# A change to a kernel

A Trainium2 kernel in raw Bass. Each change is traced through the code before it is run; then its result is given, and at the end why.

## The inputs

From the reference program:

~~~python
D_MODEL = 1024
BATCH = 1
SEQ = 512
DEPTH = 1
PLE_DIM = 256
D_FF = 2816
EPS = 1e-6
ATT_HEADS = 8
ATT_HEAD_DIM = 64
KV_LATENT = 128
IDX_HEADS = 8
IDX_HEAD_DIM = 64
TOPK_MAX = 256
Q_BLOCK = 128
ATT_SCALE = ATT_HEAD_DIM ** -0.5
IDX_W_SCALE = (IDX_HEADS ** -0.5) * (IDX_HEAD_DIM ** -0.5)
REL_BUCKETS = 32
REL_MAX_DIST = 128
HG_HEADS = 4
HG_KEY_DIM = 128
HG_VAL_DIM = 128
CHUNK = 64
ATT_WIDTH = ATT_HEADS * ATT_HEAD_DIM
IDX_Q_WIDTH = IDX_HEADS * IDX_HEAD_DIM
HG_KW = HG_HEADS * HG_KEY_DIM
HG_VW = HG_HEADS * HG_VAL_DIM
IN_SPLITS = (ATT_WIDTH, KV_LATENT, IDX_Q_WIDTH, IDX_HEAD_DIM, IDX_HEADS, HG_KW, HG_KW, HG_VW, HG_VW, D_MODEL, D_MODEL)
N_IN = sum(IN_SPLITS)
DEPTH_2 = 2
N_A_LAYERS = max(1, DEPTH_2 // 2)
N_B_LAYERS = DEPTH_2 - N_A_LAYERS
DIFF_HEADS = 8
DIFF_QK_DIM = 64
DIFF_V_DIM = 2 * DIFF_QK_DIM
T5_BUCKETS = 32
T5_MAX_DISTANCE = 128
MLA_HEADS = 16
MLA_QK_NOPE = 128
MLA_QK_ROPE = 64
MLA_V_DIM = 128
MLA_Q_LORA = 512
MLA_KV_LORA = 256
def setup_inputs(seed=0):
    out = dict(first_inputs(seed))
    for name, value in second_inputs(seed + 1).items():
        if name != "x":
            out[name + "_2"] = value
    return out
def setup_inputs(seed=0):
    import zlib
    import numpy as np
    out = dict(_drawn_inputs(seed))
    spreads = {}
    factors = {'rel_bias': 3.484,
     'kv_norm_g': 3.183,
     'b_gate': 8.0,
     'ffn2_post_g': 3.53,
     'ple_pre_g': 4.658,
     'a_q_norm_2': 2.97,
     'a_k_norm_2': 2.817,
     'a_lam_q2_2': 4.08,
     'a_lam_k2_2': 8.0,
     'a_sub_norm_2': 2.758,
     'kv_norm_2': 8.0,
     'ckv_norm_2': 7.652,
     'k_nope_norm_2': 8.0,
     'k_pe_norm_2': 8.0,
     'b_cq_norm_2': 8.0,
     'b_q_nope_norm_2': 8.0,
     'b_q_pe_norm_2': 8.0,
     'ffn_conv_b_2': 5.044,
     'ple_norm_2': 8.0}
    for name, (base, spread) in spreads.items():
        noise = np.random.default_rng([zlib.crc32(name.encode()), seed]).standard_normal(out[name].shape)
        drawn = base * np.exp(spread * noise) if base else spread * noise
        out[name] = __import__('jax').numpy.asarray(drawn.astype(out[name].dtype))
    for name, factor in factors.items():
        out[name] = (out[name] * factor).astype(out[name].dtype)
    return out
~~~

## The kernel

This version passes the check below. Parts that the changes do not touch are left out, as marked.

~~~python
import itertools
import math
from contextlib import ExitStack
import numpy as np
import concourse.bass as bass
from concourse import mybir
F32 = mybir.dt.float32
F32R = mybir.dt.float32r
BF16 = mybir.dt.bfloat16
I32 = mybir.dt.int32
U8 = mybir.dt.uint8
ALU = mybir.AluOpType
# ... lines 13 to 18 left out
KD = D // P
# ... lines 20 to 33 left out
HEADS = 8
# ... lines 35 to 45 left out
class Events:
    def __init__(self, totals, rounds, events):
        self.order = {n: list(keys) for n, keys in events.items()}
# ... lines 49 to 52 left out
    def at(self, name, key=0, i=0, back=0):
        keys = self.order[name]
        return i * len(keys) + (self.base[name] + keys.index(key) + 1 - back)
    def before(self, name, key=0, i=0):
        return self.at(name, key, i, len(self.order[name]))
class Slots:
    def __init__(self, stream, sizes, rounds):
        n = len(sizes)
        assert n % SPLIT_SLOTS == 0 and sizes[0] == sizes[1] == SLOT
        self.sizes, self.rounds, self.first = sizes, rounds, stream["next"]
        self.uses = [sum(1 for p in range(n) if p % RAW_SLOTS == r) for r in range(RAW_SLOTS)]
        self.landed_base = list(stream["landed"])
# ... lines 65 to 72 left out
        stream["next"] += rounds * n
# ... lines 74 to 89 left out
SEMS = """passed slot_hi slot_split slot_used barrier
 square square_summed mean_square log_ms rstd scaled x_hi x_lo x_lo_dve
 product act_hi act_lo evacuated squared acc_zero acc_sum added
# ... lines 93 to 104 left out
class Kernel:
    def __init__(self, nc, ctx, dram, V):
        self.nc, self.dram, self.V = nc, dram, V
# ... lines 108 to 144 left out
        (
# ... lines 146 to 149 left out
            (_, self.dsa_pt, _, self.dsa_bias, self.ql, self.dsa_e, self.dsa_o, self.gates),
# ... lines 151 to 159 left out
        ) = overlay(
# ... lines 161 to 168 left out
            [("_hole3", [P, 16 * T + kept], F32),
             ("dsa_pt", [P, 2, T], F32), ("_hole10", [P, TRI[4] + 24 - 2 * T], F32), ("dsa_bias", [P, 2, T], F32),
             ("ql", [P, 2, T], F32), ("dsa_e", [P, 3, T], F32), ("dsa_o", [P, T], F32), ("gates", [P, 2 * KD, T], F32)],
# ... lines 172 to 199 left out
        self.stream = {"next": 0, "landed": [0] * RAW_SLOTS, "user": [r - RAW_SLOTS for r in range(RAW_SLOTS)]}
# ... lines 201 to 208 left out
        i, pos = w.norm(i, pos)
# ... lines 210 to 214 left out
        i, pos = w.norm(i, pos)
# ... lines 216 to 224 left out
    def panel(self, pe, w, i, pos, out, xh, xl, k0=0, nk=8, col=0, first=True, last=True, done=True,
              ready=None):
# ... lines 227 to 248 left out
    def __init__(self, k, after=None):
        self.k, self.w, self.after, self.joined = k, None, after, after is not None
# ... lines 251 to 301 left out
class PreNorm(Stage):
    def __init__(self, k, gain, mode="square", after=None, source=None):
        self.gain, self.mode = gain, mode
        self.source = source if source is not None else after
# ... lines 306 to 313 left out
    def tensor(self, pe):
# ... lines 315 to 320 left out
        elif self.mode == "summed":
            pe.wait_ge(*self.source.last("acc_sum", 3))
            pe.matmul(k.ps[:, 7, :], k.ones, k.acc[:], start=True, stop=True).then_inc(k.sem["square_summed"], 1)
    def scalar(self, act):
        k, e = self.k, self.e
        act.preload_act_table_set("natural_log_exp_and_others")
        if self.mode == "square":
            for t in range(KD):
                if self.source is not None:
                    act.wait_ge(*self.source.h_made(t))
# ... lines 331 to 340 left out
    def low(self, eng, t):
# ... lines 342 to 344 left out
    def vector(self, dve):
        k, e = self.k, self.e
        dve.wait_ge(k.sem["rstd"], e.at("rstd"))
        for t in range(KD):
# ... lines 349 to 352 left out
            if t % 2:
                self.low(dve, t - 1).then_inc(k.sem["x_lo_dve"], 1)
    def gpsimd(self, pool):
        for t in range(1, KD, 2):
            self.low(pool, t).then_inc(self.k.sem["x_lo"], 1)
class SwigluUp(Stage):
    ROUNDS = KF // 2
    def __init__(self, k, weights, after=None):
# ... lines 361 to 412 left out
class OutProj(Stage):
# ... lines 414 to 418 left out
    def plan(self):
# ... lines 420 to 424 left out
        names = dict(added=n) if self.into is None else dict(evacuated=n)
# ... lines 426 to 453 left out
    def scalar(self, act):
# ... lines 455 to 457 left out
        with act.Fori(0, self.ROUNDS) as i:
            for j in range(4):
                if self.into is not None:
                    act.wait_ge(k.sem["slot_used"], self.w.used(i, self.last_pos(j)))
                    act.activation(self.into[:, 4 * i + j, :], k.ps[:, j, :], ACT.Copy).then_inc(k.sem["evacuated"], 1)
                    source = k.ps[:, j, :]
                else:
                    act.wait_ge(k.sem["added"], e.at("added", j, i))
                    source = k.h[:, 4 * i + j, :]
                before = e.at("acc_sum", j - 2, i) if j >= 2 else e.before("acc_sum", j + 2, i)
                act.wait_ge(k.sem["acc_sum"], before)
                act.activation(k.sq[j % 2][:], source, ACT.Square).then_inc(k.sem["squared"], 1)
# ... lines 470 to 555 left out
    def __init__(self, k, weights, conv, after=None):
# ... lines 557 to 566 left out
        at = i * 16 + (self.conv + 4 * pos + c)
# ... lines 568 to 631 left out
class Ple(Stage):
# ... lines 633 to 640 left out
    def plan(self):
# ... lines 642 to 649 left out
        self.f = k.events(1, evacuated=m, prod_a=[t for t in m if t % 4 != 3], x_hi=m, x_lo=m, log_ms=[0], rstd=[0],
# ... lines 651 to 653 left out
    def on(self, name, key=0):
        return self.k.sem[name], self.f.at(name, key)
# ... lines 656 to 665 left out
        for pos in range(2):
            k.load(sp, self.w, 0, pos, k.dram[f"ple{self.n}_proj"][pos])
        for pos in range(KD):
            k.load(sp, self.w, 0, 2 + pos, k.dram[f"ple{self.n}_gate"][pos])
    def project(self, pe, m):
        k, pos, bank = self.k, m // 4, self.BANKS[m]
# ... lines 672 to 677 left out
        if m == 7:
            pe.wait_ge(*self.on("evacuated", 0))
# ... lines 680 to 683 left out
    def tile(self, pe, m, t):
        k, pos = self.k, 2 + m
        if t == 0:
            pe.wait_ge(k.sem["slot_split"], self.w.split(0, pos))
            if m < 6:
                pe.wait_ge(*self.on("evacuated", self.BANKS.index(self.GATE_BANKS[m])))
# ... lines 690 to 724 left out
    def evacuate(self, act, m):
# ... lines 726 to 730 left out
        act.activation(k.pp[:, m, :], k.ps[:, self.BANKS[m], :], ACT.Copy).then_inc(k.sem["evacuated"], 1)
# ... lines 732 to 747 left out
    def scalar(self, act):
# ... lines 749 to 771 left out
        for m in range(KD):
# ... lines 773 to 776 left out
            if self.summed:
                made, source = ("product", k.y_ple) if self.normed else ("added", k.h)
                act.wait_ge(*self.of(made, m))
                act.activation(k.tmp[m % 4][:], source[:, m, :], ACT.Square).then_inc(k.sem["squared"], 1)
    def low(self, dve, t):
# ... lines 782 to 793 left out
    def vector(self, dve):
        k = self.k
        if self.normed:
            dve.wait_ge(*self.residual.root_made())
            for t in range(KD):
                self.residual.tile(dve, t)
                self.low(dve, t)
                if t == 0:
                    k.round_hi(dve, self.w, 0, 2)
                if t == 1:
                    k.round_hi(dve, self.w, 0, 3)
        else:
            for t in range(KD):
                self.low(dve, t)
                if t == 3:
                    k.round_hi(dve, self.w, 0, 2)
            k.round_hi(dve, self.w, 0, 3)
        if self.summed:
            dve.memset(k.acc[:], 0.0).then_inc(k.sem["acc_zero"], 1)
            dve.wait_ge(k.sem["acc_zero"], self.zero.at("acc_zero"))
        for m in range(KD):
            self.scale(dve, m)
            k.round_hi(dve, self.w, 0, 4 + m)
            dve.wait_ge(*self.of("gate", m))
            if self.normed:
                dve.tensor_tensor(k.y_ple[:, m, :], k.sq[m % 2][:], k.pp[:, m, :], ALU.mult).then_inc(k.sem["product"], 1)
            else:
                dve.tensor_tensor(k.tmp[m % 4][:], k.sq[m % 2][:], k.pp[:, m, :], ALU.mult).then_inc(k.sem["product"], 1)
                dve.wait_ge(*self.of("product", m))
                dve.tensor_tensor(k.h[:, m, :], k.tmp[m % 4][:], k.h[:, m, :], ALU.add).then_inc(k.sem["added"], 1)
            if self.summed:
                dve.wait_ge(*self.of("squared", m))
                if m:
                    dve.wait_ge(*self.of("acc_sum", m - 1))
                dve.tensor_tensor(k.acc[:], k.acc[:], k.tmp[m % 4][:], ALU.add).then_inc(k.sem["acc_sum"], 1)
    def gpsimd(self, pool):
        for pos in range(2 + KD):
            self.k.take_lo(pool, self.w, 0, pos + 2)
# ... lines 832 to 845 stand in the diff
        k = self.k
        self.count = self.FIRST + 4 * self.HEADS + self.GATES
        self.w = k.slots([SLOT] * self.count, 1)
        hd, lv = range(self.HEADS), range(LEVELS + 1)
        n, picks = range(len(self.UNITS)), range(3 * self.PICKS)
        def each(*parts):
            return [(h, *p) for h in hd for p in itertools.product(*parts)]
        up, two = range(1, LEVELS + 1), range(2)
        self.e = k.events(
            1, evacuated=range(self.count), norm_sq=[0, 1, *each()], norm_sum=[0, 1, *each()], norm_log=[0, 1, *each()],
            norm_rstd=[0, 1, *each()], norm_out=[0, 1, *each(two)], rows_turned=two, rows_out=two,
            idx_dots=n, idx_relu=n, idx_score=n, topk_masked=range(3), topk_max=picks, topk_replace=picks,
            mask_made=range(NB), hg_const=range(9), hg_sig=each(), hg_f=each(), hg_k=each(), hg_log=each(),
            hg_cum=each(range(NB)), hg_cumexp=each(), hg_q=each(), hg_qg=each(), hg_kexp=each(range(NB - 1)),
            hg_kdec=each(), hg_g=each(), hg_turn=each(two), hg_turn_out=each(two), hg_diff=each(up, two),
            hg_decay=each(up), hg_x=each(up, two), hg_a=each(lv), hg_a_out=each(lv), hg_kv=each(), hg_state=each(range(3)),
            hg_o=each(), y_hi=each(), y_lo=each())
        self.copied = k.moved("kidx_copied")
        self.done = k.moved("loaded", 3)
        self.fill = {}
        half = 2 * (self.FIRST + 4)
        for h in hd:
            places = self.BESIDE if h < self.HEADS - 1 else self.BESIDE_LAST
            for step in self.STEPS:
                own = range(half, half + places.get(step, 0))
                self.fill[(h, step)] = own
                half += len(own)
        assert half == 2 * self.count
    def on(self, name, key=0):
        return self.k.sem[name], self.e.at(name, key)
    def on_h(self, name, *key):
        return self.k.sem[name], self.e.at(name, key)
    def masks_made(self):
# ... lines 879 to 895 stand in the diff
        k = self.k
        act.dma_start(k.wuk[:], k.dram["w_uk"]).then_inc(k.dma["loaded"], 16)
        act.dma_start(k.wuv[:], k.dram["w_uv"]).then_inc(k.dma["loaded"], 16)
        act.dma_start(k.hlevels[:], k.dram["level_masks"]).then_inc(k.dma["loaded"], 16)
    def half(self, pe, n):
        k, pos = self.k, n // 2
        if n % 2 == 0:
            pe.wait_ge(k.sem["slot_split"], self.w.split(0, pos))
            if pos >= 2:
                pe.wait_ge(*self.on("evacuated", pos - 2))
        for t in range(4 * (n % 2), 4 * (n % 2) + 4):
            if pos == 0:
                pe.wait_ge(*self.x_ready(t))
            mm = k.mm3(pe, k.ps[:, pos % 2, :], pos % SPLIT_SLOTS, t * P, k.xh[:, t, :], k.xl[:, t, :], t == 0, t == 7)
        if n % 2:
            mm.then_inc(k.sem["slot_used"], 1)
    def norm_sum(self, pe, n, rows):
        k = self.k
        if n:
            pe.wait_ge(*self.on("norm_log", n - 1))
        pe.wait_ge(*self.on("norm_sq", n))
        pe.matmul(k.ps[0:rows, 7, :], k.ones[0:rows, 0:rows], k.sq[n][0:rows, :], start=True, stop=True
                  ).then_inc(k.sem["norm_sum"], 1)
    def turn_weights(self, pe):
        k = self.k
        pe.wait_ge(*self.on("evacuated", 0))
        for b in range(NB):
            mm = pe.transpose(k.ps[:, 6, b * HEADS:(b + 1) * HEADS], k.kw[64:64 + HEADS, b * P:(b + 1) * P],
                              k.ident[64:64 + HEADS, 64:64 + HEADS])
        mm.then_inc(k.sem["rows_turned"], 1)
    def turn_rows(self, pe):
        k = self.k
        pe.wait_ge(*self.on("norm_out", 1))
        pe.wait_ge(*self.on("rows_out", 0))
# ... lines 930 to 932 left out
    def dots(self, pe, n):
        k = self.k
        h, b = self.UNITS[n]
# ... lines 936 to 940 left out
        if n % 6 == 0:
            pe.wait_ge(*self.on("evacuated", 2 + n // 6))
# ... lines 943 to 946 left out
    def turn_values(self, pe, h):
        k = self.k
        pe.wait_ge(*self.on("evacuated", self.panel_of(h, "I")))
# ... lines 950 to 953 left out
    def level(self, pe, h, l):
# ... lines 955 to 966 left out
        else:
            pe.wait_ge(*self.on("idx_relu", len(self.UNITS) - 1))
# ... lines 969 to 1005 left out
    def step(self, pe, h, name):
        if name == "V":
            self.turn_values(pe, h)
        elif name == "K":
            self.turn_keys(pe, h)
        elif name == "KV":
            self.states(pe, h)
        elif name == "O":
            self.output(pe, h)
        elif name == "S":
            self.output_sum(pe, h)
        else:
            self.level(pe, h, name)
    def tensor(self, pe):
        for pos in range(self.FIRST + 4):
            for part in range(2):
                self.half(pe, 2 * pos + part)
                if pos in self.EARLY:
                    at = 6 * self.EARLY[pos] + 3 * part
                    for n in range(at, at + 3):
                        self.dots(pe, n)
            if pos == 1:
                self.norm_sum(pe, 0, 64)
            if pos == 2:
                self.norm_sum(pe, 1, P)
                self.turn_weights(pe)
            if pos == 5:
                self.turn_rows(pe)
        for h in range(self.HEADS):
            for name in self.STEPS:
                self.step(pe, h, name)
                for n in self.fill[(h, name)]:
                    self.half(pe, n)
    def target(self, pos):
        k = self.k
        if pos < self.FIRST:
            return ([k.kw[:], k.ckt_raw[:]] + [k.qi[:, n, :] for n in range(4)] + [k.qa[:, n, :] for n in range(4)])[pos]
        for h in range(self.HEADS):
            for part, tile in (("F", k.hf[:, h % 2, :]), ("Q", k.hq[:, h % 2, :]), ("G", (k.hgl0, k.hgl1)[h % 2][:]),
# ... lines 1045 to 1052 stand in the diff
                act.wait_ge(*self.on_h("hg_cum", h - 2, NB - 1))
            if pos == self.panel_of(h, "Q"):
                act.wait_ge(*self.on_h("hg_x", h - 2, LEVELS, 1))
                act.wait_ge(*self.on_h("hg_qg", h - 2))
            if pos == self.panel_of(h, "G"):
                act.wait_ge(*self.on_h("norm_out", h - 2, 1))
            if pos == self.panel_of(h, "I"):
                act.wait_ge(*self.on_h("hg_turn", h - 2, 0))
    def evacuate(self, act, pos):
        k = self.k
        act.wait_ge(k.sem["slot_used"], self.w.used(0, pos))
        self.free_again(act, pos)
        act.activation(self.target(pos), k.ps[:, pos % 2, :], ACT.Copy).then_inc(k.sem["evacuated"], 1)
    def evacuate_at(self, act, h, name):
        for n in self.fill[(h, name)]:
            if n % 2:
                self.evacuate(act, n // 2)
    def small_norm(self, act, n, rows):
        k = self.k
        act.wait_ge(*self.on("norm_sum", n))
        act.activation(k.tmp[n][0:rows, :], k.ps[0:rows, 7, :], ACT.Ln, bias=k.eps[0:rows, :], scale=1.0 / rows
                       ).then_inc(k.sem["norm_log"], 1)
        act.wait_ge(*self.on("norm_log", n))
        act.activation(k.tmp[2 + n][0:rows, :], k.tmp[n][0:rows, :], ACT.Exp, scale=-0.5).then_inc(k.sem["norm_rstd"], 1)
    def small_square(self, act, n, rows):
        k = self.k
        act.wait_ge(*self.on("evacuated", n))
        act.activation(k.sq[n][0:rows, :], (k.kw, k.ckt_raw)[n][0:rows, :], ACT.Square).then_inc(k.sem["norm_sq"], 1)
    def relu(self, act, n):
        k, b = self.k, self.UNITS[n][1]
        act.wait_ge(*self.on("idx_dots", n))
        if n >= 2:
            act.wait_ge(*self.on("idx_score", n - 2))
        act.activation(k.relu[:, n % 2, 0:P * (b + 1)], k.ps[:, 2 + n % 4, 0:P * (b + 1)], ACT.Relu
                       ).then_inc(k.sem["idx_relu"], 1)
    def shape(self, act, h, part):
# ... lines 1089 to 1091 left out
        act.wait_ge(*self.on("evacuated", self.panel_of(h, part)))
# ... lines 1093 to 1144 left out
    def scalar(self, act):
# ... lines 1146 to 1162 left out
        for pos in range(4, 8):
# ... lines 1164 to 1175 left out
        for part in "FQG":
            self.evacuate(act, self.panel_of(0, part))
# ... lines 1178 to 1180 left out
        self.evacuate(act, self.panel_of(0, "I"))
        self.decay(act, 0, 1)
        for h in range(self.HEADS):
# ... lines 1184 to 1187 left out
            for l in range(1, LEVELS + 1):
                if l < LEVELS:
                    self.decay(act, h, l + 1)
                if l == 6:
                    self.evacuate_at(act, h, "K")
                    self.keys_turned(act, h)
                    self.evacuate_at(act, h, "KV")
# ... lines 1195 to 1203 left out
            self.evacuate_at(act, h, "O")
# ... lines 1205 to 1207 left out
            self.evacuate_at(act, h, "S")
# ... lines 1209 to 1211 left out
        k, V, v = self.k, self.k.V, self.k.hvec
# ... lines 1213 to 1229 left out
        at = k.V["kidx_norm_g" if n == 0 else "kv_norm_g"]
# ... lines 1231 to 1233 left out
    def score(self, dve, n):
        k = self.k
        h, b = self.UNITS[n]
# ... lines 1237 to 1243 left out
        else:
            before = max(m for m in range(n) if self.UNITS[m][1] == b)
# ... lines 1246 to 1249 left out
    def causal(self, dve):
        k = self.k
        dve.wait_ge(*self.on("idx_score", len(self.UNITS) - 1))
# ... lines 1253 to 1364 left out
        k, at = self.k, self.k.V["hgrn_norm_g"]
# ... lines 1366 to 1379 left out
    def vector(self, dve):
# ... lines 1381 to 1388 left out
        for pos in range(4, 8):
# ... lines 1390 to 1397 left out
        self.pick(dve, next(picks))
        for pos in range(8, 12):
            k.round_hi(dve, self.w, 0, pos + 2)
            self.pick(dve, next(picks))
# ... lines 1402 to 1406 left out
        for h in range(self.HEADS):
# ... lines 1408 to 1412 left out
            for l in range(2, LEVELS + 1):
                if l < LEVELS:
                    self.diff(dve, h, l + 1)
                self.product(dve, h, l)
                self.a_out(dve, h, l - 1)
                if l == 3:
                    self.to_end(dve, h)
                if l == 7:
                    self.round_at(dve, h, "K")
                    self.round_at(dve, h, "KV")
                else:
                    self.round_at(dve, h, l - 1)
                if l in (2, 4, 6):
                    q = next(picks, None)
                    if q is not None:
                        self.pick(dve, q)
                        if q == self.PICKS - 1:
                            self.masks(dve)
            self.carried(dve, h)
            if h + 1 < self.HEADS:
                self.forget(dve, h + 1)
            self.a_out(dve, h, LEVELS)
            self.round_at(dve, h, LEVELS)
            if h + 1 < self.HEADS:
                self.scans(dve, h + 1)
                self.diff(dve, h + 1, 1)
            self.round_at(dve, h, "O")
            if h + 1 < self.HEADS:
                q = next(picks, None)
                if q is not None:
                    self.pick(dve, q)
                    if q == self.PICKS - 1:
                        self.masks(dve)
            self.normed_out(dve, h)
            self.round_at(dve, h, "S")
# ... lines 1448 to 1458 stand in the diff
        pool.wait_ge(*self.on_h("y_hi", h))
        pool.tensor_tensor(k.ybl[:, h, :], k.tmp[1][:], k.ybh[:, h, :].bitcast(F32), ALU.subtract
                           ).then_inc(k.sem["y_lo"], 1)
class DsaMerge(Stage):
    UNITS = NB * HEADS
# ... lines 1464 to 1470 stand in the diff
        k = self.k
        self.weights = k.dram["merge"]
        self.w = k.slots([SLOT] * (self.GATES + KD), 1)
        u, hd, m = range(self.UNITS), range(HEADS), range(KD)
        self.e = k.events(1, q_lat=hd, q_lat_out=hd, logits=u, row_min=u, probs_raw=u, row_recip=u, probs=u, probs_t=u,
                          probs_t_out=u, pv=u, pv_out=hd, value_proj=hd, y_hi=hd, y_lo=hd, evacuated=range(self.GATES),
                          gate=range(2 * KD), prod_a=m, prod_b=m, merged=m, x_hi=m, x_lo=m)
        self.tile_base = [k.moved(f"tile_in{j}", NB) - 16 * NB for j in range(2)]
        self.beside = {s: half for half, s in enumerate(self.BESIDE)}
    def on(self, name, key):
        return self.k.sem[name], self.e.at(name, key)
    def a_made(self, t):
        return self.on("x_lo", t)
    def bank_read(self, j):
        return self.on("prod_a", KD - 2 + j % 2)
    def gate_done(self, s):
        half = self.beside.get(s, 0)
        return half // 2 if half % 2 == 1 and half < 2 * self.GATES else None
    def gate_tile(self, n):
        return self.k.gates[:, 2 * KD - 1 - n, :]
    def sync(self, sp):
        for pos in range(self.GATES + KD):
            self.k.load(sp, self.w, 0, pos, self.weights[self.DONE + pos])
    def latent_query(self, pe, hd):
        k, own = self.k, slice(64 * (hd % 2), 64 * (hd % 2) + 64)
        if hd == 0:
            pe.wait_ge(k.dma["loaded"], self.after.done)
        if hd >= 3:
            pe.wait_ge(*self.on("y_lo", hd - 3))
        elif hd:
            pe.wait_ge(*self.on("q_lat_out", hd - 1))
        pe.matmul(k.ps[:, 5, :], k.wuk[own, hd // 2 * P:(hd // 2 + 1) * P], k.qa[own, hd // 2, :], start=True, stop=True
                  ).then_inc(k.sem["q_lat"], 1)
    def logits(self, pe, u):
# ... lines 1505 to 1540 left out
    def branch(self, pe, m, half):
        k, pos = self.k, self.GATES + m
        if half == 0:
            pe.wait_ge(k.sem["slot_split"], self.w.split(0, pos))
            pe.wait_ge(*(self.on("prod_b", m - 2) if m >= 2 else self.on("row_min", self.UNITS - 2 + m)))
# ... lines 1546 to 1548 left out
        else:
            pe.wait_ge(*(self.on("prod_a", m - 2) if m >= 2 else self.on("evacuated", self.GATES - 2 + m)))
# ... lines 1551 to 1558 left out
    def gate(self, pe, half):
        k, pos = self.k, half // 2
        if half % 2 == 0:
            pe.wait_ge(k.sem["slot_split"], self.w.split(0, pos))
            pe.wait_ge(*(self.on("evacuated", pos - 2) if pos >= 2 else
                         self.after.on("evacuated", self.after.count - 2 + pos)))
# ... lines 1565 to 1568 left out
    def filler(self, pe, half):
        if half < 2 * self.GATES:
            self.gate(pe, half)
        else:
            self.branch(pe, half - 2 * self.GATES, 0)
    def tensor(self, pe):
        self.latent_query(pe, 0)
        for s in range(self.UNITS + self.AFTER):
            if s < self.UNITS:
# ... lines 1578 to 1580 left out
            if 2 <= s < self.UNITS + 2:
# ... lines 1582 to 1602 left out
        k = self.k
        if hd >= 2:
            act.wait_ge(*self.on("row_min", NB * (hd - 2) + 3))
        else:
            act.wait_ge(*self.after.on_h("hg_turn", 2 + hd, 0))
        rows = k.dram["strip"].rearrange("(q h) s -> h q s", h=HEADS)
        act.dma_start(k.dsa_bias[:, hd % 2, :], rows[hd]).then_inc(k.dma[f"tile_in{hd % 2}"], 16)
    def exp(self, act, u):
        k, c = self.k, u % 8
        tile = k.dsa_e[:, u % 3, 0:P * (u % NB + 1)]
        act.wait_ge(*self.on("row_min", u))
        act.activation(tile, tile, ACT.Exp, bias=k.small[:, c:c + 1], scale=-1.0, accum_out=k.small[:, 16 + c:17 + c]
                       ).then_inc(k.sem["probs_raw"], 1)
    def turned_out(self, act, u):
        k, n = self.k, P * (u % NB + 1)
        act.wait_ge(*self.on("probs_t", u))
        if u >= 2:
            act.wait_ge(*self.on("pv", u - 2))
        act.activation(k.dsa_pt[:, u % 2, 0:n], k.ps[:, 2 + u % 2, 0:n], ACT.Copy).then_inc(k.sem["probs_t_out"], 1)
    def values_out(self, act, hd):
        k = self.k
        act.wait_ge(*self.on("pv", NB * hd + 3))
        if hd:
            act.wait_ge(*self.on("value_proj", hd - 1))
        act.activation(k.dsa_o[:], k.ps[:, 4, :], ACT.Copy).then_inc(k.sem["pv_out"], 1)
    def output_hi(self, act, hd):
        k, own = self.k, slice(64 * (hd % 2), 64 * (hd % 2) + 64)
        act.wait_ge(*self.on("value_proj", hd))
        act.activation(k.yah[own, hd // 2, :], k.ps[own, 5, :], ACT.Copy).then_inc(k.sem["y_hi"], 1)
    def gate_out(self, act, n):
        k = self.k
        act.wait_ge(k.sem["slot_used"], self.w.used(0, n))
        act.activation(self.gate_tile(self.DONE + n), k.ps[:, n % 2, :], ACT.Copy).then_inc(k.sem["evacuated"], 1)
    def sigmoid(self, act, m):
        k = self.k
# ... lines 1638 to 1645 stand in the diff
        k = self.k
        self.bias(act, 0)
        self.bias(act, 1)
        act.preload_act_table_set("natural_log_exp_and_others")
        self.latent_out(act, 0)
        for s in range(self.UNITS + self.AFTER):
            if s < self.UNITS:
                self.exp(act, s)
                if s % NB == 0 and NB <= s < NB * (HEADS - 1):
                    self.bias(act, s // NB + 1)
            if s % NB == 1 and s // NB + 1 < HEADS:
                self.latent_out(act, s // NB + 1)
            if 2 <= s < self.UNITS + 2:
                self.turned_out(act, s - 2)
            if s >= 6 and s % NB == 2:
                self.values_out(act, s // NB - 1)
            if s >= 7 and s % NB == 3:
                self.output_hi(act, s // NB - 1)
            if self.gate_done(s) is not None:
                self.gate_out(act, self.gate_done(s))
        self.output_hi(act, HEADS - 1)
        self.sigmoid(act, 0)
        self.sigmoid(act, 1)
        for m in range(KD):
            if m + 2 < KD:
                self.sigmoid(act, m + 2)
            act.wait_ge(*self.on("merged", m))
            act.activation(k.mh[:, m, :], k.tmp[2 + m % 2][:], ACT.Copy).then_inc(k.sem["x_hi"], 1)
    def row_min(self, dve, u):
        k, hd, b, c = self.k, u // NB, u % NB, u % 8
        if b == 0:
            dve.wait_ge(k.dma[f"tile_in{hd % 2}"], self.tile_base[hd % 2] + 16 * (hd // 2 + 1))
        dve.wait_ge(*self.on("logits", u))
        if u >= 3:
            dve.wait_ge(*self.on("probs_t", u - 3))
# ... lines 1681 to 1696 left out
    def merge(self, dve, m):
        k = self.k
        dve.wait_ge(*self.on("gate", 2 * m + 1))
        dve.wait_ge(k.sem["slot_used"], self.w.used(0, self.GATES + m))
# ... lines 1701 to 1709 left out
    def vector(self, dve):
        k = self.k
        for s in range(self.UNITS + self.AFTER):
            if s < self.UNITS:
                self.row_min(dve, s)
            if 1 <= s <= self.UNITS:
# ... lines 1716 to 1721 left out
        for m in range(KD):
            k.round_hi(dve, self.w, 0, self.GATES + m + 2)
            self.merge(dve, m)
    def gpsimd(self, pool):
        k = self.k
        for pos in range(self.GATES):
            k.take_lo(pool, self.w, 0, pos + 2)
        for m in range(KD):
            k.take_lo(pool, self.w, 0, self.GATES + m + 2)
# ... lines 1731 to 1737 left out
        self.posi, self.pos, self.rowi, self.row = k.bposi[:, n, :], k.bpos[:, n, :], k.browi[:, n, :], k.brow[:, n, :]
# ... lines 1739 to 1823 left out
class Latents(Stage):
    SIZES = [SLOT, SLOT, 4 * P, 4 * P] + [SLOT] * 4
    CKV, PE, CQ = (0, 1), 2, (3, 4, 5, 6)
    def plan(self):
        k = self.k
        self.w = k.slots(self.SIZES, 1)
        self.e = k.events(1, gained_hi=range(2 * KD), gained_lo=range(2 * KD), square_summed=[0], log_ms=[0], rstd=[0],
                          evacuated=range(7), norm_sq=range(7), norm_sum=range(3), norm_log=range(3), norm_rstd=range(3),
# ... lines 1832 to 1835 left out
    def on(self, name, key):
        return self.k.sem[name], self.e.at(name, key)
# ... lines 1838 to 1846 left out
        for pos in range(2):
# ... lines 1848 to 1863 left out
        for pos in range(2):
# ... lines 1865 to 1884 left out
        at = k.V["kv_norm" if n < KD else "attn_norm1"] + t
# ... lines 1886 to 1900 left out
    def square(self, act, n):
        k = self.k
        act.wait_ge(*self.on("evacuated", n))
# ... lines 1904 to 1971 left out
    def evacuate(self, dve, n):
# ... lines 1973 to 1976 left out
        dve.tensor_tensor(self.product(n), k.ps[:, n, :], k.rs[:], ALU.mult).then_inc(k.sem["evacuated"], 1)
# ... lines 1978 to 1981 left out
        k, V = self.k, self.k.V
# ... lines 1983 to 2026 left out
    def low(self, pool, n, dst, src, hi):
        pool.wait_ge(*self.on("x_hi", n))
        pool.tensor_tensor(dst, src, hi.bitcast(F32), ALU.subtract).then_inc(self.k.sem["x_lo"], 1)
    def gpsimd(self, pool):
        k = self.k
        for pos in (2, 3, 4, 5, 6):
            k.take_lo(pool, self.w, 0, pos)
        for m in range(2):
            self.low(pool, m, k.ckl[:, m, :], k.latk[:, m, :], k.ckh[:, m, :])
        for pos in (7, 8, 9):
            k.take_lo(pool, self.w, 0, pos)
        for m in range(4):
            self.low(pool, 2 + m, k.cql[:, m, :], k.latq[:, m, :], k.cqh[:, m, :])
class Diff(Stage):
    UNITS = 4 * HEADS
# ... lines 2042 to 2046 left out
    def plan(self):
# ... lines 2048 to 2051 left out
        order = [("Q", 0), ("K", 0), ("Q", 1), ("K", 1)]
        for h in range(1, HEADS):
            order += [("Q", h + 1), ("K", h + 1)] if h + 1 < HEADS else []
            order += [("O", h - 1)]
        order += [("O", HEADS - 1)]
        self.normed = {key: n for n, key in enumerate(order)}
        n, u, m = range(len(order)), range(self.UNITS), range(2 * self.UNITS)
# ... lines 2059 to 2062 left out
    def on(self, name, key):
        return self.k.sem[name], self.e.at(name, key)
    def item_in(self, u):
        h, b = u // 4, u % 4
        item = ("K", h + 1) if b < 2 else ("Q", h + 2)
        return (item, b % 2) if item[1] < HEADS else (None, 0)
    def sums_in(self, u):
        h, b = u // 4, u % 4
        key = {0: ("Q", h + 1), 2: ("K", h + 1), 3: ("O", h - 1)}.get(b)
# ... lines 2072 to 2076 left out
    def bank(self, key):
        name, h = key
        return self.k.ps[:, 3 + h % 2 if name == "O" else 5 + self.items.index(key) % 2, :]
    def sync(self, sp):
        for pos in range(self.VALUES + 2 * HEADS):
# ... lines 2082 to 2112 left out
    def sum_squares(self, pe, key):
# ... lines 2114 to 2119 left out
        pe.matmul(k.ps[:, 7, :], k.ones if key[0] == "O" else k.half_ones, k.tmp[n % 2][:], start=True, stop=True
                  ).then_inc(k.sem["norm_sum"], 1)
    def logits(self, pe, u):
        k, h, b = self.k, u // 4, u % 4
        if b == 0:
            pe.wait_ge(*self.on("norm_out", self.normed[("Q", h)]))
            pe.wait_ge(*self.on("norm_out", self.normed[("K", h)]))
# ... lines 2127 to 2147 left out
    def values(self, pe, u):
        k, h, b = self.k, u // 4, u % 4
        pe.wait_ge(*self.on("probs_t_out", u))
        if b == 0 and h >= 2:
            pe.wait_ge(*self.on("norm_out", self.normed[("O", h - 2)]))
# ... lines 2153 to 2160 left out
    def tensor(self, pe):
# ... lines 2162 to 2165 left out
        self.project(pe, ("K", 0), 0)
        self.sum_squares(pe, ("Q", 0))
        self.project(pe, ("K", 0), 1)
        self.project(pe, ("Q", 1), 0)
        self.sum_squares(pe, ("K", 0))
        self.project(pe, ("Q", 1), 1)
        for u in range(self.UNITS):
# ... lines 2173 to 2188 left out
    def square(self, act, key):
        k, n = self.k, self.normed[key]
        act.wait_ge(*(self.on("pv", 4 * key[1] + 3) if key[0] == "O" else self.made(key)))
# ... lines 2192 to 2194 left out
    def rstd(self, act, key):
# ... lines 2196 to 2201 left out
        act.activation(k.rs[:], k.ps[:, 7, :], ACT.Ln, bias=k.eps, scale=1.0 / (P if key[0] == "O" else 64)
                       ).then_inc(k.sem["norm_log"], 1)
        act.wait_ge(*self.on("norm_log", n))
        extra = {"Q": dict(bias=k.log_att_scale), "K": {}, "O": dict(bias=k.log_keep)}[key[0]]
# ... lines 2206 to 2220 left out
    def output_hi(self, act, h):
        k = self.k
        act.wait_ge(*self.on("norm_out", self.normed[("O", h)]))
        act.activation(k.oh[:, h, :], k.dout[:, h % 2, :], ACT.Copy).then_inc(k.sem["y_hi"], 1)
    def biases(self, act, h):
        k = self.k
        source = k.dram["bias"].rearrange("(b q h) s -> h b q s", h=HEADS, q=P)
        for b in range(NB):
            act.dma_start(k.dbias[:, h % 2, TRI[b]:TRI[b + 1]], source[h, b, :, 0:P * (b + 1)]
                          ).then_inc(k.dma[f"tile_in{h % 2}"], 16)
    def scalar(self, act):
# ... lines 2232 to 2239 left out
        self.square(act, ("K", 0))
        self.rstd(act, ("K", 0))
        self.square(act, ("Q", 1))
        for u in range(self.UNITS):
# ... lines 2244 to 2256 left out
            if b == 2 and h >= 1:
                self.square(act, ("O", h - 1))
    def norm_out(self, dve, key):
        k, n, V, (name, h) = self.k, self.normed[key], self.k.V, key
        dve.wait_ge(*self.on("norm_rstd", n))
        if name == "O":
# ... lines 2263 to 2301 left out
    def vector(self, dve):
        k = self.k
        for pos in range(self.VALUES + 1):
# ... lines 2305 to 2307 left out
        self.norm_out(dve, ("K", 0))
        k.round_hi(dve, self.w, 0, self.VALUES + 4)
        for u in range(self.UNITS):
# ... lines 2311 to 2323 left out
        for pos in range(self.VALUES + 2 * HEADS):
            self.k.take_lo(pool, self.w, 0, pos + 2)
class DiffOut(Stage):
# ... lines 2327 to 2331 left out
    BESIDE = {26: (0, 3), 27: (3, 6), 28: (6, 8), 29: (8, 10), 30: (10, 12)}
# ... lines 2333 to 2342 left out
    def on(self, name, m):
        return self.k.sem[name], self.e.at(name, m % 4, m // 4)
# ... lines 2345 to 2347 left out
        for pos in range(KD):
            self.k.load(sp, self.w, 0, pos, self.weights[pos])
    def bank_free(self, m):
        heads, last = self.heads, 2 * Diff.UNITS - 2
        if m >= 5:
            return self.on("added", m - 5)
        return heads.on(*{0: ("norm_out", heads.normed[("Q", 7)]), 1: ("norm_out", heads.normed[("K", 7)]),
                          2: ("norm_out", heads.normed[("O", 6)]), 3: ("row_min", last), 4: ("row_min", last + 1)}[m])
# ... lines 2356 to 2369 left out
    def beside(self, pe, u):
        if u in self.BESIDE:
            self.tiles(pe, *self.BESIDE[u])
# ... lines 2373 to 2375 left out
    def tensor(self, pe):
        heads, u = self.heads, Diff.UNITS
# ... lines 2378 to 2385 left out
        heads.sum_squares(pe, ("O", HEADS - 1))
# ... lines 2387 to 2389 left out
    def scalar(self, act):
        k, heads, u = self.k, self.heads, Diff.UNITS
# ... lines 2392 to 2394 left out
        heads.square(act, ("O", 7))
        heads.rstd(act, ("O", 7))
# ... lines 2397 to 2402 left out
    def vector(self, dve):
        k, heads = self.k, self.heads
        heads.combine(dve, Diff.UNITS - 1)
# ... lines 2406 to 2409 left out
        heads.norm_out(dve, ("O", 7))
# ... lines 2411 to 2425 left out
        for pos in range(KD):
            self.k.take_lo(pool, self.w, 0, pos + 2)
class Mla(Stage):
    PAIRS = 8
    UNITS = 8 * PAIRS
    FIRST = ("V0", "V1", "V2", "V3", "K0", "K1", "PE", "Q0", "Q1")
# ... lines 2432 to 2438 left out
    def plan(self):
        k = self.k
        self.w = k.slots([SLOT] * 20, 1)
        order = [(0, name) for name in self.FIRST]
# ... lines 2443 to 2453 left out
        u, five = range(self.UNITS), range(len(normed))
# ... lines 2455 to 2463 left out
        at = 5 * (r // 2) + (0 if r % 2 == 0 else 3)
# ... lines 2465 to 2467 left out
    def on(self, name, key):
        return self.k.sem[name], self.e.at(name, key)
# ... lines 2470 to 2483 left out
        for pos in range(20):
# ... lines 2485 to 2500 left out
    def project(self, pe, r, name):
# ... lines 2502 to 2505 left out
        elif 3 <= n < 7:
            pe.wait_ge(*self.after.on("evacuated", n))
# ... lines 2508 to 2550 left out
    def logits(self, pe, u):
        k, r, j, b = self.k, u // 8, u // 4 % 2, u % 4
        if b == 0:
            pe.wait_ge(*self.on("norm_out", self.normed[(r, f"Q{j}")]))
            pe.wait_ge(*self.on("norm_out", self.normed[(r, f"K{j}")]))
# ... lines 2556 to 2588 left out
    def tensor(self, pe):
# ... lines 2590 to 2602 left out
        for u in range(self.UNITS):
# ... lines 2604 to 2630 left out
    def rstd(self, act, r, name):
# ... lines 2632 to 2640 left out
        extra = {} if name[0] == "K" else dict(bias=k.log_scale)
# ... lines 2642 to 2660 left out
    def scalar(self, act):
# ... lines 2662 to 2673 left out
        for u in range(self.UNITS):
# ... lines 2675 to 2691 left out
        k, n, V = self.k, self.normed[(r, name)], self.k.V
# ... lines 2693 to 2721 left out
    def vector(self, dve):
# ... lines 2723 to 2732 left out
        for u in range(self.UNITS):
# ... lines 2734 to 2751 left out
        for pos in range(20):
            self.k.take_lo(pool, self.w, 0, pos + 2)
class MlaOut(Stage):
# ... lines 2755 to 2766 left out
    def on(self, name, m):
        return self.k.sem[name], self.e.at(name, m % 4, m // 4)
# ... lines 2769 to 2771 left out
        for pos in range(16):
            self.k.load(sp, self.w, 0, pos, self.weights[pos])
    def tensor(self, pe):
        k, heads, u = self.k, self.heads, Mla.UNITS
        for pos, (m, half) in enumerate(self.ORDER):
# ... lines 2777 to 2798 left out
    def scalar(self, act):
        k, heads, u = self.k, self.heads, Mla.UNITS
# ... lines 2801 to 2808 left out
    def vector(self, dve):
        k, heads, u = self.k, self.heads, Mla.UNITS
# ... lines 2811 to 2827 left out
        for pos in range(16):
            self.k.take_lo(pool, self.w, 0, pos + 2)
def build_stages(k, V):
# ... lines 2831 to 2853 left out
    merge = add(DsaMerge(k, add(MixHeads(k, norm))))
    out = add(OutProj(k, "w_out", k.mh, k.ml, KD, k.y_mix, after=merge))
# ... lines 2856 to 2868 left out
def program(nc, dram, V):
    ctx = ExitStack()
    with ctx:
        k = Kernel(nc, ctx, dram, V)
        stages = build_stages(k, V)
        first = next(s for s in stages if isinstance(s, Input))
# ... lines 2875 to 2895 left out
        def split_ahead(piece, eng, s):
            if s is first:
                w = next(s.w for s in stages if s.w)
# ... lines 2899 to 2927 left out
def _tiles(w):
    K, M = w.shape[0] // P, w.shape[1] // P
    return np.ascontiguousarray(w.reshape(K, P, M, P).transpose(2, 1, 0, 3)).reshape(M, P, K * P)
# ... lines 2931 to 2958 left out
def kernel(**inputs):
# ... lines 2960 to 2968 left out
    V, cols = {}, []
    def vec(name, v):
        V[name] = sum(c.shape[1] for c in cols)
# ... lines 2972 to 3001 left out
    arrays["merge"] = np.concatenate([np.stack([panel(3272, 8), panel(4296, 8)], 1).reshape(16, P, D), both])
# ... lines 3003 to 3016 left out
    for n, (table, name, pos) in enumerate(((a["rel_bias"], "iota", np.arange(T, dtype=np.int32)),
                                            (a["rel_bias_table_2"], "pos", a["positions_2"][0]))):
        before = np.concatenate([np.zeros_like(table[:1]), table[:-1]])
# ... lines 3020 to 3055 left out
    dram = {n: nc.dram_tensor("in_" + n, v.shape, mybir.dt.from_np(v.dtype), kind="ExternalInput").ap()
            for n, v in arrays.items()}
    dram["out"] = nc.dram_tensor("out", (P, KD * T), F32, kind="ExternalOutput").ap()
    dram["strip"] = nc.dram_tensor("strip", (P * HEADS, T), F32).ap()
    dram["bias"] = nc.dram_tensor("bias", (T * HEADS, T), F32).ap()
# ... lines 3061 to 3064 left out
~~~

## The check

Each version is built for the chip and then run in the instruction-level simulator with its race detector on. The run must end, and the outputs must be finite and agree with the reference within bounds. A version can fail by a data race, a semaphore race, a deadlock, NaN or inf, wrong values, a read of memory that it has not written, or a refusal by the build. The simulator fills memory that was never written with NaN and refuses most reads of bytes that still belong to an earlier tile. The race detector takes semaphore waits and drains, with what follows from them, as order. Queue order serves between TensorE's matmuls and transposes, except in the row-tile case below; on another engine it does not order a compute instruction's write after an earlier compute instruction's read, whatever the distance. It also counts as data races, when nothing orders them, two engines on one PSUM bank and 32-partition quadrant, reads included; two matmuls from different row tiles of one tiling mode into one bank and quadrant; and two Pool instructions in which different Q7 cores both read or both write the same 16 partitions, the cores being counted from each operand's start partition. A wait on an engine's compute instruction covers its earlier compute instructions. Most reads of SBUF or PSUM bytes last written under another tensor's name are refused, padding included.

## Change 1, to the kernel above

~~~diff
--- before.py
+++ after.py
@@ -832,14 +832,14 @@
 class MixHeads(Stage):
     HEADS = 4
     FIRST = 10
-    GATES = 10
+    GATES = 0
     PICKS = TOPK // 8
     OUT_BANK, NORM_BANK = 2, 3
     EARLY = {4: 0, 5: 1, 6: 2, 7: 3}
     UNITS = [(2 * g + j, b) for g in range(4) for b in range(1, NB) for j in range(2)]
     STEPS = ("V", 0, 1, 2, 3, 4, 5, "K", 6, "KV", 7, "O", "S")
-    BESIDE = {"V": 1, 0: 1, 1: 1, 2: 1, 3: 1, 4: 1, "K": 1, "KV": 1, 7: 2, "O": 1, "S": 1}
-    BESIDE_LAST = {1: 1, 2: 1, 3: 1, 4: 1, "K": 1, "KV": 1, 7: 1, "O": 1}
+    BESIDE = {0: 1, 1: 1, 2: 1, 3: 1, 4: 1, "K": 1, "KV": 1, 7: 1}
+    BESIDE_LAST = {}
     def __init__(self, k, norm):
         super().__init__(k, norm)
     def plan(self):
@@ -879,17 +879,13 @@
         return self.on("mask_made", NB - 1)
     def panel_of(self, h, part):
         at = self.FIRST + "FQGI".index(part)
-        return at if h == 0 else at + 4 + 6 * (h - 1)
-    def gate_pos(self, n):
-        return self.FIRST + 4 * min(n // 2 + 2, self.HEADS) + n
+        return at if h == 0 else at + 4 * h
     def sync(self, sp):
         k = self.k
         source = {pos: k.dram["mix_first"][pos] for pos in range(self.FIRST)}
         for h in range(self.HEADS):
             for n, part in enumerate("FQGI"):
                 source[self.panel_of(h, part)] = k.dram["hgrn"][4 * h + n]
-        for n in range(self.GATES):
-            source[self.gate_pos(n)] = k.dram["merge"][n]
         for pos in range(self.count):
             k.load(sp, self.w, 0, pos, source[pos])
     def inputs(self, act):
@@ -1045,8 +1041,7 @@
                                ("I", k.hvt[:, h % 2, :])):
                 if pos == self.panel_of(h, part):
                     return tile
-        n = next(n for n in range(self.GATES) if self.gate_pos(n) == pos)
-        return k.gates[:, 2 * KD - 1 - n, :]
+        raise ValueError(pos)
     def free_again(self, act, pos):
         for h in range(2, self.HEADS):
             if pos == self.panel_of(h, "F"):
@@ -1448,11 +1443,12 @@
         assert next(picks, None) is None
     def gpsimd(self, pool):
         k = self.k
-        low = {self.panel_of(h + 1, "I") + 4: h for h in range(self.HEADS - 1)}
+        low = {self.panel_of(h + 1, "I") + 2: h for h in range(self.HEADS - 2)}
         for pos in range(self.count):
             k.take_lo(pool, self.w, 0, pos + 2)
             if pos in low:
                 self.output_low(pool, low[pos])
+        self.output_low(pool, self.HEADS - 2)
         self.output_low(pool, self.HEADS - 1)
     def output_low(self, pool, h):
         k = self.k
@@ -1464,7 +1460,7 @@
     AFTER = 3
     DONE = MixHeads.GATES
     GATES = 2 * KD - DONE
-    BESIDE = [5 * n // 2 + 1 for n in range(2 * GATES)] + [UNITS, UNITS + 1]
+    BESIDE = list(range(2 * GATES + 2))
     def __init__(self, k, heads):
         super().__init__(k, heads)
     def plan(self):
@@ -1638,8 +1634,7 @@
         for g in range(2):
             n = 2 * m + g
             at = k.V["b_gate"] + KD * g + m
-            act.wait_ge(*(self.on("evacuated", n - self.DONE) if n >= self.DONE else
-                          self.after.on("evacuated", self.after.gate_pos(n))))
+            act.wait_ge(*self.on("evacuated", n))
             act.activation(self.gate_tile(n), self.gate_tile(n), ACT.Sigmoid, bias=k.vecs[:, at:at + 1]
                            ).then_inc(k.sem["gate"], 1)
     def scalar(self, act):
~~~

### Trace

1. Diff in order.
   - `MixHeads.GATES` goes 10 to 0, and `BESIDE`/`BESIDE_LAST` are redistributed. This moves the PE halves, evacuations and roundings between steps.
   - `panel_of` becomes `at + 4 * h`, and `gate_pos` and its loads from `merge` go.
   - `target` loses its `gates` branch.
   - The Pool's `low` map changes, and `output_low` of head 2 moves behind the loop.
   - `DsaMerge` gets `DONE = 0`, `GATES = 16` and `BESIDE = list(range(34))`, touching banks 0 and 1 and `gates`.
   - `sigmoid` waits on its own `evacuated`.

2. Counts. `count = 10 + 4*4 + 0 = 26`. The new `BESIDE` sums to 8 and the last head to 0. `half = 2*14 = 28`, plus 3*8 = 24, gives 52 = 2*26, so `assert half == 2 * self.count` holds. Before, it was 28 + 3*12 + 8 = 72 = 2*36. `DsaMerge` has 16 + 8 = 24 slots. The passing counts were 36 and 14, so both totals are 50 and the weight stream leaves the pair at the same `next`. The old 36 and 14 and the new 26 and 24 are all even. `pos % 2` bank parity is kept, and `take_lo(pos + 2)` indicates two split slots.

3. Panels. `panel_of(1, F..I)` = 14..17, head 2 = 18..21, head 3 = 22..25. All 26 positions 0..25 have a source, so `source[pos]` raises no KeyError. `target(pos)` finds every pos of 10..25, so the new `raise` is not reached. `merge[self.DONE + pos]` now runs 0..23. The array is 16 gate panels followed by `both`, the same order as before with the start at 0.

4. Head 0 on PE. The halves are step 0:28, 1:29, 2:30, 3:31, 4:32, K:33, KV:34, 7:35. Does every panel have its split slot in time? The convention rounds pos+2 after pos is used. Pos 14 and 15 are rounded in the run-up, 16 after half 29 (step 1), 17 after half 31 (step 3), 18 after half 33 (K) and 19 after half 35 (step 7). PE needs 16 at step 4, 17 at KV, and 18 in head 1 step 0. DVE calls `round_at(h, l - 1)` generically for steps 1..5, then K and KV at l=7, then 7. The K rounding sits behind `product(7)` and `a_out(6)`. PE reaches level 6 without split 18, so no cycle forms.

5. Bank waits. Half 32 waits on `evacuated` 14, half 34 on 15, and head 1's half 36 on 16. The ACT evacuations now fall at steps 1, 3, K and 7. At K, `evacuate_at(act, h, "K")` stands before `keys_turned`. It needs half 33, which PE issues right after `turn_keys`, before it needs `keys_turned`. ACT has already issued `decay(7)` in that same l=6 trip, so DVE is not starved. The ACT calls for steps 0..4 and 7 are in lines left out. The passing version used such calls for steps 0, 2, 4 and 7; whether 1 and 3 are called is not printed. K and KV are printed.

6. Could ACT shape head h+1 before its panel is evacuated? F now comes at step 1 instead of 0, Q at 3 instead of 2, G at K instead of 4, and I at 7 instead of KV. The positions of the `shape` calls are left out. On DVE the first printed use, `forget(dve, h + 1)`, follows the whole level loop. PE half 35 stands behind level 7, whose product DVE issues inside that loop. The printed lines show no cycle.

7. Panel reuse. `free_again` for h=2 waits on `hg_cum` (0, 3), `hg_x` (0), `hg_qg` (0), `norm_out` (0, 1) and `hg_turn` (0). All are head 0 events. The evacuations happen in head 1 and the waits are intact, so later evacuation only relaxes them.

8. Pool. `low = {17+2: 0, 21+2: 1}` = {19: 0, 23: 1}. At pos 19 it takes lo of 21, rounded at head 1 step 3, then waits `y_hi` 0. This comes before head 1's `normed_out`. Pos 23 takes 25, at head 2 step 3, then head 1's output. Pos 25 takes 27, rounded at head 2 step 7, and only then come `output_low(2)` and `output_low(3)`. A reuse of `k.tmp[1]` by head 3 needs `y_lo` 2. Pool reaches it after head 2's end with no further take_lo in front. Slots 26 and 27, positions 0 and 1 of the merge stage, are split before those waits. The `y_lo` increments stay in head order.

9. Waits lost in the last head. PE had halves there with `evacuated` waits, and now has none. Does `latent_query(0)` into bank 5, or the first gate into bank 0, lose its cover? `gate` waits on `self.after.on("evacuated", self.after.count - 2 + pos)`, that is 24 for bank 0 and 25 for bank 1. Those are exactly the last evacuations of these banks by parity. The old wait at step 7 of head 3 was only on `evacuated` 33, from step 4, so it did not cover the ACT tail. The body of `output_sum` is left out. The old waits visible before `latent_query(0)` reached no later, so bank 5 cannot have rested on `evacuated` 35.

10. Merge schedule. `beside` = {s: s} for 0..33, and the loop runs 35 steps. Halves 0..31 go through `gate`; 32 and 33 go through `branch(0,0)` and `branch(1,0)` at s = 32 and 33, as before. `gate_done(s)` returns s//2 for odd s up to 31, so `gate_out` runs 16 times. Step 0 gives None. First: gate 0 at s=0,1, evacuated at s=1. Middle: pos 8 at s=16 waits `evacuated` 6, made at s=13. Last: pos 15 at s=30 waits `evacuated` 13, made at s=27. Each is earlier, so PE and ACT do not cross.

11. DVE rounding in merge is partly in lines left out. The tail rounds `self.GATES + m + 2` = 18..25, so the step loop must cover 2..17, one for each completed gate. The old completions fell on s = 3, 8, 13, 18, 23, 28, covering all residues mod 4. The denser schedule puts no new kind of neighbour beside them.

12. `gates` memory. Gate n writes index 15-n. Indices 15..6 were written by ACT from pos 18 on inside `MixHeads`, and now by ACT from s=1 of the next stage. The order gained by the former waits still precedes them. Indices 5..0 were written from s=3 and now come from s=21. No overlaid reader is exposed by a later write. `sigmoid` reads `gate_tile(n)` after `evacuated` n, with n = 0..15 in `range(16)`. All 16 tiles are written by then. PSUM to SBUF by ACT Copy is legal.

13. Tail of merge. `branch` half 1 for m=0,1 waits on `evacuated` 14 and 15, the last users of banks 0 and 1. `slot_used` for `GATES + m` is 16..23. Both match.

14. Weighing. The riskiest new accesses are the first merge gates into banks 0 and 1, closed by the `after.count - 2 + pos` wait. The ACT evacuations at odd steps rest on unprinted calls, whose PE and DVE counterparts are generic. No printed line gives a race, cycle or wrong index, so the forecast is a pass.

Verdict before the run: it passes the check (chance of passing: 83 in 100).

### Result

The version passed the check. It also gave the right result on a Trainium2 chip.

## Why change 1 passed

A near version deadlocked:

~~~text
DeadlockException: Deadlock detected!
simulate(): machine quiescent with 18 timeline(s) still parked — deadlock:
  core 0 I-10885: parked on SemWait { wait: SyncWait { sync_type: semaphore, id: 133, ant_name: Some("norm_out"), wait_mode: sem_ge_imm, wait_value: Some(74), wait_reg: None }, receive_overhead_ns: 8 }
  core 0 I-15019: parked on SemWait { wait: SyncWait { sync_type: semaphore, id: 156, ant_name: Some("y_lo"), wait_mode: sem_ge_imm, wait_value: Some(67), wait_reg: None }, receive_overhead_ns: 11 }
[cut]
~~~

From that version to this one:

~~~diff
--- before.py
+++ after.py
@@ -1444,9 +1444,10 @@
     def gpsimd(self, pool):
         k = self.k
-        low = {self.panel_of(h + 1, "I") + 2: h for h in range(self.HEADS - 1)}
+        low = {self.panel_of(h + 1, "I") + 2: h for h in range(self.HEADS - 2)}
         for pos in range(self.count):
             k.take_lo(pool, self.w, 0, pos + 2)
             if pos in low:
                 self.output_low(pool, low[pos])
+        self.output_low(pool, self.HEADS - 2)
         self.output_low(pool, self.HEADS - 1)
     def output_low(self, pool, h):
~~~

The easiest place to break was the Pool's schedule of `output_low`. `GATES = 0` shrinks `count` from 36 to 26, and `return at if h == 0 else at + 4 * h` puts `panel_of(3, "I")` at 25. The loop `for pos in range(self.count)` ends at pos 25.

The near version's map over `range(self.HEADS - 1)` gives the keys 19, 23 and 27 for heads 0, 1 and 2. Key 27 is never visited, so `self.output_low(pool, 2)` never runs. One `y_lo` increment is missing, as is head 2's part of `k.ybl`. The passing kernel had its last key at 29 + 4 = 33, inside 36.

The near run parked on `y_lo` at 67 and `norm_out` at 74. The message names neither the issuing lines nor the head. Likely a reuse of `k.tmp[1]` for head 3 waits for the missing increment, and the `norm_out` wait is either held up behind it or part of the same stall.

Here the map stops at head 1, and `self.output_low(pool, self.HEADS - 2)` stands behind the loop, before the call for the last head. All four heads increment `y_lo`, in order. The deciding rule comes from the code: every event that `each()` plans must be issued once, or waits computed from it are not met.

The trace in hindsight. Step 8 decided it: keys 19 and 23, then `output_low(2)` and `output_low(3)` behind the loop, so all four `y_lo` increments occur. It did not work out that the old range would put head 2 at key 27, past the last pos 25, and step 14 ranked the first merge gates as riskiest instead. 

Steps 5, 6, 9 and 11 rested partly on left-out lines: the ACT calls at steps 1 and 3, the `shape` calls, `output_sum`, and the merge rounding. The pass settles for the checker that these evacuations and roundings are issued in a workable order. The separate chip run gave the right result.

To carry over. When a loop's count shrinks and work is triggered by keys computed from positions, compute every key against the new range; a key past the end silently drops its call and its semaphore increment.
